# A change to a kernel

A Trainium2 kernel in Tile. Each change is traced through the code before it is run; then its result is given, and at the end why.

## The inputs

From the reference program:

~~~python
D_MODEL = 1024
BATCH = 1
SEQ = 512
DEPTH = 2
DEC_BATCH = 1
DEC_SEQ = 256
PAST_LEN = 128
GRID_W = 64
CHUNK = 128
A_WIDTH = D_MODEL // 2
A_GROUPS = 4
A_GROUP_DIM = A_WIDTH // A_GROUPS
NA_HEADS = 8
NA_HEAD_DIM = (D_MODEL - A_WIDTH) // NA_HEADS
NA_WIDTH = NA_HEADS * NA_HEAD_DIM
NA_KH_MAX = 8
NA_KW = 16
DIFF_HEADS = 8
DIFF_HEAD_DIM = D_MODEL // DIFF_HEADS // 2
DIFF_WIDTH = DIFF_HEADS * 2 * DIFF_HEAD_DIM
D_FF = 4 * D_MODEL
Q_BLOCK = 128
LN_EPS = 1e-5
DEEPNORM_ALPHA = (2 * DEPTH) ** 0.25
DEEPNORM_BETA = (8 * DEPTH) ** -0.25
kernel_name = "hybrid_gmlp_natten_diffattn_encoder"
_first_inputs = setup_inputs
_narrow_inputs = setup_inputs
~~~

The reference program's inputs, by name, type and shape:

~~~text
x_prompt: float32 [1, 512, 1024]
x_sample: float32 [1, 256, 1024]
l0_w_in: float32 [1024, 2560]
l0_w_out: float32 [1024, 1024]
l0_gate_ln_g: float32 [512]
l0_gate_ln_b: float32 [512]
l0_w_spatial: float32 [4, 128, 128]
l0_b_spatial: float32 [4, 128]
l0_na_rpb: float32 [8, 15, 31]
l0_ln1_g: float32 [1024]
l0_ln1_b: float32 [1024]
l0_w_ff1: float32 [1024, 4096]
l0_w_ff2: float32 [4096, 1024]
l0_ln2_g: float32 [1024]
l0_ln2_b: float32 [1024]
l1_w_in: float32 [1024, 3072]
l1_w_out: float32 [1024, 1024]
l1_lambda_q1: float32 [64]
l1_lambda_k1: float32 [64]
l1_lambda_q2: float32 [64]
l1_lambda_k2: float32 [64]
l1_subln_g: float32 [128]
l1_ln1_g: float32 [1024]
l1_ln1_b: float32 [1024]
l1_w_ff1: float32 [1024, 4096]
l1_w_ff2: float32 [4096, 1024]
l1_ln2_g: float32 [1024]
l1_ln2_b: float32 [1024]
~~~

## The kernel

This version passes the check below. Parts that the changes do not touch are left out, as marked.

~~~python
import math
from contextlib import ExitStack
import numpy as np
import concourse.bass as bass
import concourse.tile as tile
from concourse import mybir
from concourse.masks import make_identity
F32 = mybir.dt.float32
F32R = mybir.dt.float32r
AF = mybir.ActivationFunctionType
ALU = mybir.AluOpType
P = 128
D = 1024
NK = 8
NP, NS = 512, 256
NT = NP + NS
TT = NT // P
SPANS = [(0, 384), (384, 768)]
THIRDS = [(0, 256), (256, 512), (512, 768)]
NHEAD = 8
DH = 64
GRID_W = 64
KW = 16
RPB_R, RPB_C = 15, 31
BLK = (16, 32)
ROWS = (8, 4)
ROWLEN = (64, 128)
PAD = (17, 48)
RPB_ROWS = (15, 7)
DFF = 4096
EPS = 1e-5
ALPHA = 4.0 ** 0.25
LAM_INIT = 0.8 - 0.6 * math.exp(-0.3)
BIG = 1e30
HALVES = ((slice(0, DH), slice(DH, P)), (slice(DH, P), slice(0, DH)))
def flat(*lists):
    return [q for l in lists for q in l]
def weave(main, fill, held=0, free=0, lead=1.0, pre=0, ready=lambda fn: True):
    total_m, total_f = sum(c for c, _ in main), sum(c for c, _ in fill)
    done, i = 0.0, 0
    used = 0.0
    while used < pre and i < len(fill):
        used += fill[i][0]
        fill[i][1]()
        i += 1
    for n, (c, fn) in enumerate(main):
        fn()
        done += c
        while i < (len(fill) if n + 1 >= held else min(free, len(fill))) and used * total_m < done * total_f * lead and ready(fill[i][1]):
            used += fill[i][0]
            fill[i][1]()
            i += 1
    for _, fn in fill[i:]:
        fn()
def run(jobs):
    for _, fn in jobs:
        fn()
class Trunk:
    def __init__(self, ctx, tc, a, outs):
        self.ctx, self.tc, self.nc, self.a, self.outs = ctx, tc, tc.nc, a, outs
        nc = self.nc
        keep = ctx.enter_context(tc.tile_pool(name="keep", bufs=1))
        self.keep = keep
        self.psum = ctx.enter_context(
            tc.tile_pool(name="psum", bufs=1, space=bass.MemoryType.PSUM))
        self.small = ctx.enter_context(tc.tile_pool(name="small", bufs=1))
        self.wpool = ctx.enter_context(tc.tile_pool(name="wpool", bufs=1))
        self.xH = keep.tile([P, NK, NT], F32R, name="xh")
        self.xL = keep.tile([P, NK, NT], F32R, name="xl")
        self.nat = [keep.tile([P, D], F32, name=f"nat{t}") for t in range(TT)]
        self.ones = keep.tile([P, P], F32, name="ones")
        nc.vector.memset(self.ones, 1.0 / P)
        self.ident = keep.tile([P, P], F32, name="ident")
        make_identity(nc, self.ident)
        self.eps = keep.tile([P, 1], F32, name="eps")
        nc.vector.memset(self.eps, EPS)
        self.inv = keep.tile([P, 1], F32, name="inv")
        nc.vector.memset(self.inv, -1.0 / D)
        self.half = keep.tile([P, 1], F32, name="half")
# ... lines 80 to 84 left out
        self.hpool = ctx.enter_context(tc.tile_pool(name="hscr", bufs=1, space=bass.MemoryType.DRAM))
        self.edge = ctx.enter_context(tc.tile_pool(name="edge", bufs=1, side="right"))
        self.edge.tile([P, 8], F32, name="edge")
    def uid(self, s):
        self.n += 1
        return f"{s}{self.ph}_{self.n}"
    def bank(self, tag="ps"):
        return self.psum.tile([P, 512], F32, tag=tag, name=self.uid(tag), bufs={"ps": 3, "pa": 5}[tag])
    def warm(self, n):
        ps = self.bank("pa")[:, :P]
        for _ in range(n):
            self.nc.tensor.matmul(ps, self.ones, self.ones, start=True, stop=True)
    def stat(self, w=1):
        return self.small.tile([P, w], F32, tag=f"st{w}", name=self.uid("st"), bufs=20)
    def tok(self, t):
        return slice(t * P, (t + 1) * P)
    def mm3(self, ps, lh, ll, rh, rl, start, stop, more=False):
        kw = dict(skip_group_check=True) if more else {}
        mm = self.nc.tensor.matmul
        mm(ps, lh, rh, start=start, stop=False, **kw)
        mm(ps, lh, rl, start=False, stop=False, **kw)
        mm(ps, ll, rh, start=False, stop=stop, **kw)
    def split(self, src, hi, lo):
        self.nc.scalar.copy(hi, src)
        self.nc.vector.tensor_sub(lo, src, hi.bitcast(F32))
    def weights(self, src, pool=None, spare=False, parts=1, between=None):
        nc = self.nc
        raw = self.wpool.tile([P, D], F32, tag="raw", name=self.uid("raw"), bufs=3)
        if pool is None:
            hi, lo = [self.wpool.tile([P, D], F32R, tag="w", name=self.uid(n), bufs=8) for n in ("wh", "wl")]
        else:
            hi, lo = [pool.tile([P, D], F32R, tag="w2", name=self.uid(n)) for n in ("wh", "wl")]
        for i in range(parts):
            cs = slice(i * D // parts, (i + 1) * D // parts)
            nc.sync.dma_start(raw[:, cs], src[:, cs])
            nc.scalar.copy(hi[:, cs], raw[:, cs])
            (nc.gpsimd if spare else nc.vector).tensor_tensor(lo[:, cs], raw[:, cs], hi[:, cs].bitcast(F32), op=ALU.subtract)
            if between and i == 0:
                between()
        return hi, lo
    def proj_span(self, ws, a, b, evac, step=1):
        box = {}
        def q(k0):
            def f():
                if k0 == 0:
                    box["ps"] = self.bank()[:, :b - a]
                for k in range(k0, k0 + step):
                    wh, wl = [w[:, k * P:(k + 1) * P] for w in ws()]
                    self.mm3(box["ps"], wh, wl, self.xH[:, k, a:b], self.xL[:, k, a:b], k == 0, k == NK - 1)
                if k0 + step == NK:
                    evac(box["ps"], a, b)
            return f
        return [(1.28 * (b - a) * step, q(k)) for k in range(0, NK, step)]
    def row(self, t, vec, n=D):
        self.nc.sync.dma_start(t, bass.AP(tensor=vec.tensor, offset=vec.offset, ap=[[0, P], [1, n]]))
    def col(self, vec, name):
        t = self.keep.tile([P, 1], F32, name=name)
        self.nc.sync.dma_start(t, bass.AP(tensor=vec.tensor, offset=vec.offset, ap=[[1, P], [1, 1]]))
        return t
    def power(self, var, scale=1.0):
        ve, rs = self.stat(), self.stat()
        self.nc.vector.tensor_scalar(ve, var, scale, EPS, op0=ALU.mult, op1=ALU.add)
        self.pow = self.nc.gpsimd.tensor_tensor(rs, ve, self.half, op=ALU.pow)
        return rs
    def gate_norm(self, ps, xs, junk, g, b):
        nc = self.nc
        means, rs = [], []
        for p, x in zip(ps, xs):
            sm = self.stat()
            means.append(self.stat())
            nc.scalar.activation(x, p, AF.Gelu_apprx_tanh, accum_out=sm)
            nc.vector.tensor_scalar(means[-1], sm, -1.0 / 512, None, op0=ALU.mult)
        for x, mean, p in zip(xs, means, ps[:4] + [junk(), junk()]):
            sq = self.stat()
            nc.scalar.activation(p, x, AF.Square, bias=mean, scale=1.0, accum_out=sq)
            rs.append(self.power(sq, 1.0 / 512))
        for x, mean, r in zip(xs, means, rs):
            nc.vector.scalar_tensor_tensor(x, x, mean, g, op0=ALU.add, op1=ALU.mult)
            nc.vector.scalar_tensor_tensor(x, x, r, b, op0=ALU.mult, op1=ALU.add)
            yield
    def norm(self, x, sums, junk, g, b):
        nc = self.nc
        mean, sq = self.stat(), self.stat()
        nc.vector.scalar_tensor_tensor(mean, sums[0], sums[1], self.inv, op0=ALU.add, op1=ALU.mult)
        nc.scalar.activation(junk, x, AF.Square, bias=mean, scale=1.0, accum_out=sq)
        rs = self.power(sq, 1.0 / D)
        nc.vector.scalar_tensor_tensor(x, x, mean, g, op0=ALU.add, op1=ALU.mult)
        nc.vector.scalar_tensor_tensor(x, x, rs, b, op0=ALU.mult, op1=ALU.add)
    def last_norm(self, x, sums, part, g, b, junk, dst):
        nc = self.nc
        first, sq1 = part
# ... lines 176 to 187 left out
        for h in (one, two):
            nc.vector.scalar_tensor_tensor(x[:, h], x[:, h], rs, b[:, h], op0=ALU.mult, op1=ALU.add)
            nc.sync.dma_start(dst[:, h], x[:, h])
    def first_half(self, x, total, junk):
        mean, sq = self.stat(), self.stat()
        self.nc.vector.tensor_scalar(mean, total, -2.0 / D, None, op0=ALU.mult)
        self.nc.scalar.activation(junk[:, :512], x[:, :512], AF.Square, bias=mean, scale=1.0, accum_out=sq)
        return mean, sq
    def turn(self, t):
        nc = self.nc
        cs = self.tok(t)
        def q(i):
            def f():
                ps = self.bank("pa")
                for j in range(4):
                    k = 4 * i + j
                    nc.tensor.transpose(ps[:, j * P:(j + 1) * P], self.nat[t][:, k * P:(k + 1) * P], self.ident)
                self.split(ps.rearrange("p (k c) -> p k c", c=P),
                           self.xH[:, 4 * i:4 * i + 4, cs], self.xL[:, 4 * i:4 * i + 4, cs])
            return f
        return [(440, q(i)) for i in range(2)]
    def nat_group(self, ws, act, t, nh, first, total=None):
        nc = self.nc
        cs = slice(nh * 512, nh * 512 + 512)
        ps = self.bank()
# ... lines 213 to 221 left out
        else:
            nc.vector.scalar_tensor_tensor(x, ps, 1.0, x, op0=ALU.mult, op1=ALU.add, accum_out=total)
    def nat_quanta(self, ws, n, act, first):
        return [(656 * n, lambda t=t, nh=nh: self.nat_group(ws, act, t, nh, first))
                for t in range(TT) for nh in range(2)]
    def nat_last(self, ws, act, gb, junk, lag=2, out=False):
        nc = self.nc
        g, b = gb
# ... lines 230 to 252 left out
    def load_gb(self, pool, tag, g, b):
        out = []
        for v in (g, b):
            out.append(pool.tile([P, D], F32, tag=tag, name=self.uid("gb")))
            self.row(out[-1], v)
        return out
    def after_norm(self, jobs):
        left = TT - len(self.turns)
        for i, (a, b) in enumerate(THIRDS):
            while left < 2 * i + 2:
                run(self.turns.pop(0))
                left += 1
            for ws, spans in jobs:
                run(spans(a, b))
                if self.turns:
                    run(self.turns.pop(0))
                    left += 1
    def lazy(self, fn):
        box = []
        def get():
            if not box:
                box.append(fn())
            return box[0]
        return get
    def softmax_part(self, ps, bneg, pool, width):
        nc = self.nc
        p = pool.tile([P, self.pw], F32, tag="p", name=self.uid("p"))[:, :width]
        mn, sm, r = self.stat(), self.stat(), self.stat()
        nc.vector.tensor_tensor_reduce(out=p, in0=ps, in1=bneg, scale=1.0, scalar=3e38,
                                       op0=ALU.add, op1=ALU.min, accum_out=mn)
        nc.scalar.activation(p, p, AF.Exp, bias=mn, scale=-1.0, accum_out=sm)
        nc.vector.reciprocal(r, sm)
        return p, r, sm
    def keys(self, t):
        if t >= 4:
            return 0, 2, 4
        return (self.first[t], self.count[t], 0) if self.near else (0, 4, 0)
    def attention(self, pl, prob, values, emit):
# ... lines 291 to 294 left out
        def s(t):
            def f():
                p[t] = prob(t)
            return f
        def tr(t):
            def f():
                if "pt" not in box:
                    box["pt"] = [pl.tile([P, offs[-1]], F32R, tag="pt", name=self.uid("pt")) for _ in range(2)]
                    box["st"] = [pl.tile([P, 2, NS], F32R, tag="sp", name=self.uid("sp")) for _ in range(2)]
# ... lines 304 to 341 left out
        S = [(self.cost_s * (self.cost_r if t >= 4 else self.keys(t)[1] / 4) + (self.cost_x if t == 2 else 0), s(t))
             for t in range(TT)]
        T = [(self.cost_t * self.keys(t)[1], tr(t)) for t in range(TT)]
        V = [(1800 if self.near else 2600, pv(True)), (660 if self.near else 990, pv(False))]
        return S, T, V
    @staticmethod
    def runs(steps):
        out, i = [], 0
        while i < len(steps):
            j = i + 1
            while j < len(steps) and (j == i + 1 or steps[j] - steps[j - 1] == steps[i + 1] - steps[i]):
                j += 1
            out.append((i, j))
            i = j
        return out
    def qk_job(self, pool, src, scale, out, spare=False, stack=False):
        nc = self.nc
        ws = self.lazy(lambda: self.weights(src, spare=spare))
        def evac(ps, a, b):
            if "t" not in out:
                out["t"] = pool().tile([P, 2, NT], F32R, tag="h", name=self.uid("qk"))
            hi, lo = out["t"][:, 0, a:b], out["t"][:, 1, a:b]
            if stack:
                assert scale is not None or self.scored >= (3 if a == 0 else 5)
                for n, (own, other) in enumerate(HALVES):
                    hi = out["t"][own, n, a:b]
                    nc.scalar.activation(hi, ps[own], AF.Copy, scale=scale or 1.0)
                    if scale is None:
                        nc.scalar.copy(out["t"][other, n, a:b], ps[own])
                    else:
                        nc.vector.scalar_tensor_tensor(out["t"][other, n, a:b], ps[own], scale, hi.bitcast(F32),
                                                       op0=ALU.mult, op1=ALU.subtract)
                if scale is None:
                    for n, (own, _) in enumerate(HALVES):
                        nc.vector.tensor_sub(self.kl[own, n, a:b], ps[own], out["t"][own, n, a:b].bitcast(F32))
            elif scale is None:
                self.split(ps, hi, lo)
            else:
                nc.scalar.activation(hi, ps, AF.Copy, scale=scale)
                nc.vector.scalar_tensor_tensor(lo, ps, scale, hi.bitcast(F32), op0=ALU.mult, op1=ALU.subtract)
        def quanta(a, b):
            qs = self.proj_span(ws, a, b, evac)
            if stack and scale is None:
                qs[-1][1].after = 3 if a == 0 else 5
            return qs
        return ws, quanta
    def key_lows(self, pool):
        self.scored = TT
        self.kl = pool.tile([P, 2, NT], F32R, tag="kl", name=self.uid("kl"))
        for n, (_, other) in enumerate(HALVES):
            self.nc.gpsimd.memset(self.kl[other, n, :].bitcast(F32), 0.0)
    def v_job(self, pool, src, out, stack=False):
        ws = self.lazy(lambda: [self.weights(src[i]) for i in range(2)])
        def q(t, k0):
            def f():
                cs = self.tok(t)
                if "v" not in out:
                    if stack:
                        v = out["v"] = pool().tile([P, TT, 4, 2 * DH], F32R, tag="v", name=self.uid("v"))
                        out["parts"] = [v[:, :, :, s] for s in (slice(0, DH), slice(DH, 2 * DH))]
                    else:
                        out["v"] = [pool().tile([P, TT, 256], F32R, tag="v", name=self.uid("v")) for _ in range(2)]
# ... lines 404 to 409 left out
                if k0 == 4:
                    if stack:
                        self.split(out["ps"].rearrange("p (h d) -> p h d", d=DH), *[v[:, t] for v in out["parts"]])
                    else:
                        self.split(out["ps"], out["v"][0][:, t, :], out["v"][1][:, t, :])
            return f
        return ws, [(1320, q(t, k0)) for t in range(TT) for k0 in (0, 4)]
    def o_job(self, src, tiles, first):
        ws = self.lazy(lambda: [self.weights(s) for s in src])
        return ws, self.nat_quanta(ws, len(src), self.act_h(tiles), first)
    def act_h(self, tiles):
        return lambda j, t: (tiles()[j][:, 0, self.tok(t)], tiles()[j][:, 1, self.tok(t)])
    def fillers(self, per_unit):
        jobs = [(u, j) for u, js in enumerate(per_unit) for j in js]
        out = [[] for _ in per_unit]
        for i, (u, (ws, quanta)) in enumerate(jobs):
            if i == 0:
                out[u].append((0, ws))
            if i + 1 < len(jobs):
                out[u].append((0, jobs[i + 1][1][0]))
            out[u] += flat(*[quanta(a, b) for a, b in SPANS]) if callable(quanta) else quanta
        return out
    def pipeline(self, mains, fills, wait, lag=2):
        carry = []
        for u, (S, T, V) in enumerate(mains):
            main = S[:lag] + carry
            held = len(main)
            for t in range(lag, TT):
                main += [S[t], T[t - lag]]
            carry = T[TT - lag:] + V
            if u == len(mains) - 1:
                main += [(wait, fn) for _, fn in T[TT - lag:]]
                carry = V
            weave(main, fills[u], held, 12, 1.08 if self.near else 1.04, (1500 if self.near else 3600) if u else 0,
                  lambda fn: self.scored >= getattr(fn, "after", 0))
        run(carry)
    def side(self, name, side, bufs):
        guard = self.tc.tile_pool(name=name, bufs=1, side=side, reuse_waits="tile")
        m = guard.__enter__()
        class Side:
            tags = set(bufs)
            def tile(s, shape, dt, tag, name):
                return m.tile(shape, dt, tag=tag, name=name, bufs=bufs[tag])
            def end(s):
                guard.__exit__(None, None, None)
        return Side()
    @staticmethod
    def both(left, right):
        class Both:
            def tile(s, shape, dt, tag, name):
                return (right if tag in right.tags else left).tile(shape, dt, tag, name)
        return Both()
    def mix0(self, ahead):
        nc, a = self.nc, self.a
        left = self.side("m0l", "left", dict(h=9))
        right = self.side("m0r", "right", dict(v=1, p=4, pt=2, sp=2, tb=1, b=1, mk=1, kl=1))
        pl = self.both(left, right)
        qs, ks, vs = [{} for _ in range(4)], [{} for _ in range(4)], [{} for _ in range(2)]
        aT, bT = [], []
        def qjob(p):
            return self.qk_job(lambda: pl, a["wf0"][4 + p], -0.125, qs[p], stack=True)
        def kjob(p):
            return self.qk_job(lambda: pl, a["wf0"][8 + p], None, ks[p], stack=True)
        def vjob(g):
            return self.v_job(lambda: pl, a["wva0"][g], vs[g], True)
        def ojob(i, n, tiles, first):
            return self.o_job([a["wo0"][i + j] for j in range(n)], tiles, first)
        us = {}
        def ujob(g):
            ws = self.lazy(lambda: self.weights(a["wf0"][g]))
            def evac(ps, c, d):
                u = us[g, c] = pl.tile([P, 512], F32, tag="p", name=self.uid("u"))[:, :d - c]
                self.gelu = nc.scalar.activation(u, ps, AF.Gelu_apprx_tanh)
            return ws, flat(self.proj_span(ws, 0, NP, evac), self.proj_span(ws, NP, NT, evac))
        def mixed(g, sample):
            base, n, nb, w = (NP, 2, 2, 64) if sample else (0, 4, 4, 32)
            if not sample:
                aT.append(pl.tile([P, 2, NT], F32R, tag="h", name=self.uid("aT")))
            at = aT[g]
            cs = slice(base, base + n * P)
            mp = self.bank("pa")[:, :n * P]
            gs = slice((4 * sample + g) * P, (4 * sample + g + 1) * P)
            for j in range(n):
                i = 4 * sample + j
                nc.tensor.matmul(mp[:, j * P:(j + 1) * P], vc[i // 3][:, i % 3, g * P:(g + 1) * P],
                                 wsb[:, gs], start=True, stop=True)
            mx = pl.tile([P, 512], F32, tag="p", name=self.uid("mx"))[:, :n * P]
            bb = bsb[:, gs].rearrange("p (b s) -> p b s", s=w)[:, :, None, :].to_broadcast([P, nb, n, w])
            nc.vector.tensor_add(mx.rearrange("p (b t s) -> p b t s", t=n, s=w),
                                 mp.rearrange("p (t b s) -> p b t s", b=nb, s=w), bb)
            nc.vector.tensor_mul(mx, mx, us[g, base])
            self.split(mx, at[:, 0, cs], at[:, 1, cs])
        per = [[qjob(0), kjob(0)], [ujob(0)], [ujob(1)], [ujob(2)], [ujob(3)]]
        oA = ojob(2, 2, lambda: aT[2:4], False)
        per += [[vjob(0)], [qjob(1), kjob(1)], [ojob(0, 2, lambda: aT[:2], True)], [qjob(2), kjob(2)],
                [vjob(1)], [qjob(3), kjob(3)], [(oA[0], oA[1][:6])], [(oA[0], oA[1][6:])]]
        last = self.lazy(lambda: [self.weights(a["wo0"][4 + j], spare=True) for j in range(4)])
        fills = self.fillers(per)
        self.ph = "V"
        self.near, self.first, self.count, self.pw = True, (0, 0, 1, 2), (2, 3, 3, 2), 512
        self.warm(8)
        vps = [self.bank("pa" if t < 4 else "ps") for t in range(TT)]
        for k in range(NK):
            if k == 3:
                scratch, stores = self.na_rows(pl)
            if k == 6:
                for dst, src in stores:
                    nc.sync.dma_start(dst, src)
            xr = pl.tile([P, NT], F32, tag="h", name=self.uid("xr"))
            def ask():
                for c, d in SPANS if k == 0 else [(0, NT)]:
                    nc.sync.dma_start(xr[:, c:d], a["xt"][k][:, c:d])
                if k == 0:
                    c, d = SPANS[0]
                    self.split(xr[:, c:d], self.xH[:, 0, c:d], self.xL[:, 0, c:d])
# ... lines 525 to 530 left out
            wh, wl = [w[:, (k % 2) * 512:(k % 2) * 512 + 512] for w in ws]
            for t in range(TT):
                cs = self.tok(t)
                self.mm3(vps[t], self.xH[:, k, cs], self.xL[:, k, cs], wh, wl, k == 0, k == NK - 1)
# ... lines 535 to 539 left out
        gates = pl.tile([P, 3, 512], F32, tag="h", name="gates")
        gg, gb = gates[:, 0, :], gates[:, 1, :]
        self.row(gg, a["gate_g"], 512)
        self.row(gb, a["gate_b"], 512)
        wsb, bsb = [pl.tile([P, 1024], F32, tag="pt", name=n) for n in ("wsb", "bsb")]
        nc.sync.dma_start(wsb, a["wsp"])
        self.row(bsb, a["bsp"], 1024)
        for ws, _ in per[3]:
            ws()
        self.na_copies(scratch, 1)
        vg, vc = [[pl.tile([P, 3, 512], F32, tag="h", name=f"{n}{h}") for h in range(2)] for n in ("vg", "vc")]
        gated = self.gate_norm(vps, [vg[i // 3][:, i % 3, :] for i in range(TT)],
                               lambda: pl.tile([P, 512], F32, tag="p", name=self.uid("junk")), gg, gb)
        for i, _ in enumerate(gated):
            base, n, w = (0, 4, 32) if i < 4 else (4, 2, 64)
            j = i - base
            for t in range(base, base + n):
                nc.sync.dma_start(vc[t // 3][j * w:(j + 1) * w, t % 3, :],
                                  vg[i // 3][(t - base) * w:(t - base + 1) * w, i % 3, :])
        for ws, _ in per[4]:
# ... lines 560 to 563 left out
        with self.tc.high_priority(200):
            run(fills[0])
        for g in range(4):
            run(fills[1 + g])
            if g == 3:
                for t in range(TT):
                    nc.sync.dma_start(self.nat[t], a["x"][self.tok(t), :])
            mixed(g, 0)
# ... lines 572 to 575 left out
        with self.tc.issue_after(load.ins):
            self.constants(pl)
        fills[-1].insert(len(fills[-1]) * 2 // 3, (0, last))
        mains = []
        self.pw = 384
        for h in range(8):
            mains.append(self.na_unit(pl, h, qs, ks, vs, bT, tables))
        self.pipeline(mains, fills[5:], 1170)
        right.end()
        ahead()
        self.ph = "O0"
        gb = self.load_gb(pl, "h", a["ln10_g"], a["ln10_b"])
        self.nat_last(last, self.act_h(lambda: bT), gb,
                      lambda: pl.tile([P, D], F32, tag="h", name=self.uid("junk")), 3)
        left.end()
    def na_unit(self, pl, h, qs, ks, vs, bT, tables):
        nc = self.nc
        pr, n = divmod(h, 2)
        rows = slice(n * DH, n * DH + DH)
        box, raws = {}, self.raws
        self.cost_s, self.cost_r, self.cost_x, self.cost_t = 560, 0.62, 600, 122
        def prob(t):
            if t == 0:
                self.ph = f"N{h}"
                box["bn"] = self.na_table(pl, tables, raws[h])
            if t == 3 and h + 1 < NHEAD:
                raws.append(self.na_load(pl, tables, h + 1))
            self.scored = t
            k0, c, base = self.keys(t)
            cs, keys = self.tok(t), slice((base + k0) * P, (base + k0 + c) * P)
            q, k = qs[pr]["t"], ks[pr]["t"]
            s = self.bank("pa")[:, :c * P]
            nc.tensor.matmul(s, q[:, n, cs], k[:, n, keys], start=True, stop=False)
            nc.tensor.matmul(s, q[:, n, cs], self.kl[:, n, keys], start=False, stop=True)
            p, r, _ = self.softmax_part(s, box["bn"][t], pl, c * P)
            nc.scalar.activation(p, p, AF.Copy, scale=r)
            return p
        def values():
            return vs[pr // 2]["v"][:, :, h % 4]
        def emit(o, cs):
            if len(bT) == pr:
                bT.append(pl.tile([P, 2, NT], F32R, tag="h", name=self.uid("bT")))
            x = pl.tile([P, 512], F32, tag="p", name=self.uid("x"))[rows, :cs.stop - cs.start]
            nc.scalar.copy(x, o[HALVES[n][1]])
            nc.vector.tensor_add(x, o[rows], x)
            self.split(x, bT[pr][rows, 0, cs], bT[pr][rows, 1, cs])
        return self.attention(pl, prob, values, emit)
    def na_rows(self, pl):
        nc, a = self.nc, self.a
        dp = self.ctx.enter_context(self.tc.tile_pool(name="scr", bufs=1, space=bass.MemoryType.DRAM))
        scratch, stores = [], []
        for s in range(2):
            w, rows, rl = BLK[s], ROWS[s], ROWLEN[s]
            n = RPB_ROWS[s] * rl
            sm = pl.tile([P, n], F32, tag=("b", "h")[s], name=self.uid("rpb"))[:NHEAD, :]
# ... lines 631 to 635 left out
            base = dp.tile([NHEAD, n], F32, name=f"rpbp{s}")
            stores.append((base, sm))
            step = rows * rl + w
            scratch.append((base, dp.tile([NHEAD, P * step + w], F32, name=f"rpbs{s}"), step))
        return scratch, stores
    def na_masks(self, pl):
        nc, a = self.nc, self.a
        mk = pl.tile([P, 256], F32, tag="mk", name="mk")
        tmp = pl.tile([P, 512], F32, tag="p", name="mtmp")
        cols = self.keep.tile([P, 6], F32, name="cols")
        masks, at = {}, 0
        for s in range(2):
            w, rows, rl = BLK[s], ROWS[s], ROWLEN[s]
            cl, lo, hi = [cols[:, 3 * s + i:3 * s + i + 1] for i in range(3)]
            nc.sync.dma_start(cl, bass.AP(tensor=a["col"].tensor, offset=a["col"].offset + s * P, ap=[[1, P], [1, 1]]))
            nc.vector.tensor_scalar(lo, cl, float(w - 8), None, op0=ALU.add)
            nc.vector.tensor_scalar(hi, cl, float(w + 8), None, op0=ALU.add)
            X = tmp[:, s * 256:s * 256 + 3 * w]
            nc.gpsimd.iota(X, pattern=[[1, 3 * w]], base=0, channel_multiplier=0, allow_small_or_imprecise_dtypes=True)
            edge = tmp[:, s * 256 + 128:s * 256 + 130]
            nc.vector.tensor_scalar(edge[:, 0:1], hi, float(w + 16), None, op0=ALU.max)
            nc.vector.tensor_scalar(edge[:, 1:2], lo, float(16 if s == 0 else 48), None, op0=ALU.min)
            nb = 4 if s == 0 else 2
            kinds = [("first", 0, w, 2 * w, lo, edge[:, 0:1])]
            if s == 0:
                kinds.append(("mid", 1, 0, 3 * w, lo, hi))
            kinds.append(("last", nb - 1, 0, 2 * w, edge[:, 1:2], hi))
            for kind, t, x0, n, l, h in kinds:
                m, v = mk[:, at:at + n], tmp[:, s * 256 + 136:s * 256 + 136 + n]
                at += n
                nc.vector.tensor_scalar(m, X[:, x0:x0 + n], l, BIG, op0=ALU.is_lt, op1=ALU.mult)
                nc.vector.tensor_scalar(v, X[:, x0:x0 + n], h, BIG, op0=ALU.is_ge, op1=ALU.mult)
                nc.vector.tensor_add(m, m, v)
                masks[4 * s + t] = (m, x0, n)
        masks[2] = masks[1]
        return masks
    def na_copies(self, scratch, s):
        w, rows, rl = BLK[s], ROWS[s], ROWLEN[s]
        base, sc, step = scratch[s]
        for r in range(rows):
            self.nc.sync.dma_start(
                bass.AP(tensor=sc.tensor, offset=sc.offset + r * w * step,
                        ap=[[P * step + w, NHEAD], [step + 1, w], [1, rows * rl]]),
                bass.AP(tensor=base.tensor, offset=base.offset + (rows - 1 - r) * rl,
                        ap=[[RPB_ROWS[s] * rl, NHEAD], [0, w], [1, rows * rl]]))
    def na_load(self, pl, tables, h):
        raw = pl.tile([P, 768], F32, tag="tb", name=self.uid("tb"))
        for s in range(2):
            w, rows, rl = BLK[s], ROWS[s], ROWLEN[s]
            _, sc, step = tables[1][s]
            first = h * (P * step + w) + PAD[s] - 1 - (0 if s == 0 else 16)
            self.nc.sync.dma_start(
                raw[:, 384 * s:384 * s + 384].rearrange("p (i x) -> p i x", x=3 * w),
                bass.AP(tensor=sc.tensor, offset=sc.offset + first, ap=[[step, P], [rl, rows], [1, 3 * w]]))
        return raw
    def na_table(self, pl, tables, raw):
        nc = self.nc
        masks = tables[0]
        bn = pl.tile([P, 1408], F32, tag="b", name=self.uid("bn"))
        out, at = [None] * TT, 0
        for s in range(2):
            w, rows = BLK[s], ROWS[s]
            rv = raw[:, 384 * s:384 * s + 384].rearrange("p (i x) -> p i x", x=3 * w)
            for t in ((0, 1, 3) if s == 0 else (4, 5)):
# ... lines 700 to 710 left out
    SEQ = ("P1", "P5", "P6", "P3", "P7", "P2", "P4")
    BANK = {"P1": "a", "P6": "a", "P7": "a", "P4": "a", "P5": "d", "P3": "d", "P2": "b"}
    def fturn(self, t, box):
        nc = self.nc
        cs, c1 = self.tok(t), self.tok(t % 3)
# ... lines 716 to 718 left out
        def move(src, dh, dl):
            ps = self.bank("pa")
            for j in range(4):
                self.nc.tensor.transpose(ps[:, j * P:(j + 1) * P], src[:, j * P:(j + 1) * P], self.ident)
            self.split(ps.rearrange("p (k c) -> p k c", c=P), dh, dl)
        def main(i, src):
            ks = slice(4 * i, 4 * i + 4)
            move(src, self.xH[:, ks, cs], self.xL[:, ks, cs])
        def extra(i, src):
            xh, xl = box["x"]
            move(src, xh[:, i, :, c1], xl[:, i, :, c1])
        def t1():
            d = box[t] = self.wpool.tile([P, D], F32, tag="raw", name=self.uid("td"), bufs=3)
            nc.vector.tensor_sub(d[:, lo], x[:, lo], y[:, lo])
            main(0, d[:, lo])
        def t3():
            d = box[t][:, hi]
            nc.vector.tensor_sub(d, x[:, hi], x[:, lo])
            extra(1, d)
        def t2():
            d = box[t]
            nc.vector.tensor_sub(d[:, lo], x[:, hi], d[:, lo])
            extra(0, d[:, lo])
        def t4():
            d = box[t]
            nc.vector.tensor_sub(d[:, lo], y[:, hi], d[:, lo])
            extra(2, d[:, lo])
# ... lines 746 to 750 left out
    def operand(self, src, pool=None):
        if pool is None:
            w = self.wpool.tile([P, 2, 512], F32R, tag="w", name=self.uid("wh"), bufs=8)
        else:
            w = pool.tile([P, 2, 512], F32R, tag="w2", name=self.uid("wh"))
        self.split(src, w[:, 0, :], w[:, 1, :])
        return w[:, 0, :], w[:, 1, :]
    def ffn(self, layer, ahead=None):
# ... lines 759 to 761 left out
        NPAIR, EARLY, SUPER = 16, 3, [tuple(range(8)), tuple(range(8, 14))]
# ... lines 763 to 767 left out
        for p in range(EARLY):
            raw = self.wpool.tile([P, D], F32, tag="raw", name=self.uid("raw"), bufs=3)
# ... lines 770 to 774 left out
        tile = lambda tag, shape, dt=F32, pool=left: pool.tile(shape, dt, tag=tag, name=self.uid(tag))
        raws, F, hs, right = {}, {}, {}, []
        xh, xl = [tile(n, [P, 3, 4, 384], F32R) for n in ("xh", "xl")]
        box["x"] = xh, xl
        def load(p):
            if p < NPAIR:
                if p > 1:
                    raws[p] = tile("rw", [P, 8, 512])
                nc.sync.dma_start(raws[p][:, 2:6, :].rearrange("p (j h) c -> p j (h c)", j=2),
                                  w1[2 * p:2 * p + 2].rearrange("j p c -> p j c"))
# ... lines 785 to 790 left out
        hd = [self.hpool.tile([len(g), 7, P, 384], F32, name=f"hd{layer}{i}") for i, g in enumerate(SUPER + [(14, 15)])]
        one, two = slice(0, 384), slice(384, 768)
        X = {"P1": (0, one), "P2": (4, one), "P3": (4, two), "P5": (0, two), "P6": 0, "P7": 1, "P4": 2}
# ... lines 794 to 803 left out
        HAVE = {("P1",): 2, ("P5", "P6"): slice(0, 7, 6), ("P3", "P7"): slice(1, 8, 6), ("P2", "P4"): slice(3, 6, 2), ("P4",): 5}
        used, at = [0], [0]
        def summed(p):
            r = raws[p]
            nc.vector.tensor_tensor(r[:, 0], r[:, 4], r[:, 5], op=add)
            nc.vector.tensor_tensor(r[:, 6:8], r[:, 0:4:2], r[:, 2:6:2], op=sub)
            nc.vector.tensor_tensor(r[:, 1], r[:, 3], r[:, 6], op=sub)
        def prepare(upto=len(groups)):
            while at[0] < upto:
# ... lines 813 to 822 left out
                else:
                    h, l = [self.wpool.tile([P, 2, 512], F32R, tag="w", name=self.uid(n), bufs=8) for n in ("wh", "wl")]
# ... lines 825 to 852 left out
        def squared(p, x, src, dst):
            nc.scalar.activation(x, src, AF.Relu)
            nc.scalar.activation(dst, x, AF.Square)
        def first(p):
            f = F[p]
            if p not in hs:
                hs[p] = tile("hs", [P, 8, 384], pool=right[0])
            squared(p, f["t1"], f["t1"], hs[p][:, 0 if p >= 14 else 4])
            if "s1" in f:
                third(p)
        def third(p):
            h = hs[p]
            if p < 14:
                nc.vector.tensor_tensor(h[:, 2:4], h[:, 1:5:3], h[:, 4:8:3], op=sub)
# ... lines 867 to 897 left out
        def store(p):
            s = 0 if p < 8 else 1 if p < 14 else 2
            n = 7 if p < 14 else 4
            nc.sync.dma_start(hd[s][p - (0, 8, 14)[s], :n].rearrange("o p c -> p o c"), hs[p][:, :n])
        turns = self.turns
        self.turns = []
        T = {t: [fn for _, fn in q] for t, q in zip((3, 4, 5), turns)}
# ... lines 905 to 940 left out
    def quarter(self, t, w2, p, i, j):
        first = w2[2 * p + i]
        self.nc.sync.dma_start(t, bass.AP(tensor=first.tensor, offset=first.offset + 512 * j,
                                          ap=[[D, P], [2 * P * D, 2], [1, 512]]))
        return t
    def heads(self, layer, w2):
        self.ph = f"G{layer}0"
        return [self.quarter(self.wpool.tile([P, 2, 512], F32, tag="raw", name=self.uid("raw"), bufs=3), w2, 2 * c, 0, 0)
                for c in range(3)]
    def second(self, layer, left, right, SUPER, hd, w2, ahead, store, heads):
# ... lines 951 to 954 left out
        tile = lambda tag, shape, dt=F32, pool=left: pool.tile(shape, dt, tag=tag, name=self.uid(tag))
        W = [P, 2, 512]
        X = {(0, c): t for c, t in enumerate(heads)}
        Y, Z, V = {}, {}, {}
        SLOT = {"P1": 4, "P5": 1, "P6": 2, "P3": 6, "P7": 3, "P2": 5, "P4": 0}
# ... lines 960 to 962 left out
        def weight(s, n, c):
            p = SUPER[s][2 * c]
            if n == "P1" and (s, c) not in X:
                X[s, c] = self.quarter(tile("gx", W), w2, p, 0, 0)
            elif n == "P5":
                Y[s, c] = self.quarter(tile("gy", W), w2, p, 0, 1)
            elif n == "P6":
                Z[s, c] = self.quarter(tile("gz", W, pool=right), w2, p, 1, 1)
            elif n == "P2":
                V[s, c] = self.quarter(tile("gz", W, pool=right), w2, p, 1, 0)
        def hidden(s, n, c):
            hin[s, n, c] = tile("hi", [P, 2, 384])
            nc.sync.dma_start(hin[s, n, c], hd[s][2 * c:2 * c + 2, SLOT[n]].rearrange("j p c -> p j c"))
        def fetch(i):
            if i < len(units):
                weight(*units[i])
                hidden(*units[i])
        def halves(x):
            q = tile("hq", [P, 2, 768], F32R)
            self.split(x.rearrange("p j c -> p (j c)"), q[:, 0], q[:, 1])
            return q
        def prepare(i):
# ... lines 985 to 1002 left out
            w = [self.wpool.tile(W, F32R, tag="w", name=self.uid(v), bufs=8) for v in ("wh", "wl")]
# ... lines 1004 to 1027 left out
        def heavy(j, pool, tag):
            raw = self.wpool.tile([P, D], F32, tag="raw", name=self.uid("raw"), bufs=3)
            nc.sync.dma_start(raw, w2[28 + j])
            hi, lo = [tile(tag, [P, D], F32R, pool=pool) for _ in range(2)]
            self.split(raw, hi, lo)
            return hi, lo
# ... lines 1034 to 1039 left out
        right = self.side(f"g{layer}r", "right", dict(gz=4, gb=3))
        self.quarter(X[0, 3], w2, SUPER[0][6], 0, 0)
        self.quarter(Y[0, 0], w2, SUPER[0][0], 0, 1)
        LEAD, AHEAD = 3, 6
# ... lines 1044 to 1065 left out
        def act(j, t):
            return [hq[j][:, i, self.tok(t)] for i in range(2)]
        if ahead:
            ahead()
        gb = self.load_gb(right, "gb", a[f"ln2{layer}_g"], a[f"ln2{layer}_b"])
        self.turning = self.turn
        self.nat_last(lambda: ws, act, gb, lambda: right.tile([P, D], F32, tag="gb", name=self.uid("junk")), 2, ahead is None)
# ... lines 1073 to 1075 left out
    def mix1(self, ahead):
# ... lines 1077 to 1080 left out
        def unit(h):
# ... lines 1082 to 1105 left out
            def values():
                return [v[:, :, (h % 2) * P:(h % 2) * P + P] for v in vs[h // 2]["v"]]
            def emit(o, cs):
                if len(aT) == h:
                    aT.append(pl.tile([P, 2, NT], F32R, tag="h", name=self.uid("aT")))
                out = aT[h]
                w = cs.stop - cs.start
                sq = pl.tile([P, 512], F32, tag="p", name=self.uid("sq"))[:, :w]
                nc.scalar.activation(sq, o, AF.Square)
                def rms():
                    ms = self.bank("pa")[:, :w]
                    nc.tensor.matmul(ms, ones, sq, start=True, stop=True)
                    nc.scalar.activation(sq, ms, AF.Ln, bias=self.eps, scale=1.0)
                    nc.scalar.activation(sq, sq, AF.Exp, scale=-0.5)
                    nc.vector.tensor_mul(sq, o, sq)
                    nc.scalar.activation(out[:, 0, cs], sq, AF.Copy, scale=gcol)
                    nc.vector.scalar_tensor_tensor(out[:, 1, cs], sq, gcol, out[:, 0, cs].bitcast(F32),
                                                   op0=ALU.mult, op1=ALU.subtract)
                pend.append(rms)
            return self.attention(pl, prob, values, emit)
        def qjob(h):
            return self.qk_job(lambda: pl, a["wf1"][h], -0.125, qs[h], False, True)
        def kjob(h):
            return self.qk_job(lambda: pl, a["wf1"][8 + h], None, ks[h], False, True)
        def vjob(g):
            return self.v_job(lambda: pl, a["wva1"][g], vs[g])
        def ojob(g):
            return self.o_job([a["wo1"][2 * g + j] for j in range(2)], lambda: aT[2 * g:2 * g + 2], g == 0)
        lead = [qjob(0), kjob(0), qjob(1)]
        per = []
        for h in range(8):
# ... lines 1137 to 1145 left out
            per.append(js)
        fills = self.fillers(per)
        last = self.lazy(lambda: [self.weights(a["wo1"][4 + j]) for j in range(4)])
        fills[-1].insert(len(fills[-1]) * 2 // 3, (0, last))
        self.ph = "D"
        for ws, _ in lead:
            ws()
        yield
        left = self.side("m1l", "left", dict(h=8))
        right = self.side("m1r", "right", dict(v=2, p=7, pt=2, sp=2, tb=1, kl=1))
        pl = self.both(left, right)
        lam, ones, gcol = self.lam, self.ones, self.gcol
        self.near, self.pw = False, 512
        self.key_lows(pl)
        al = pl.tile([P, 1280], F32, tag="tb", name="al")
        parts = [(al[:, :896], 0, [[16, 7], [64, 8], [1, 16]], -48), (al[:, 896:], 1, [[32, 3], [64, 4], [1, 32]], -32)]
        for part, s, pattern, base in parts:
            pos = self.stat()
            nc.sync.dma_start(pos, bass.AP(tensor=a["pos"].tensor, offset=a["pos"].offset + s * P, ap=[[1, P], [1, 1]]))
            nc.vector.tensor_scalar(pos, pos, -1.0, None, op0=ALU.mult)
            nc.gpsimd.iota(part, pattern=pattern, base=base, channel_multiplier=0, allow_small_or_imprecise_dtypes=True)
            nc.scalar.activation(part, part, AF.Abs, bias=pos, scale=1.0)
        self.after_norm(lead)
        self.pipeline([unit(h) for h in range(8)], fills, 2535, 3)
        while pend:
            pend.pop(0)()
        right.end()
        ahead()
        self.ph = "O1"
        gb = self.load_gb(pl, "h", a["ln11_g"], a["ln11_b"])
        self.nat_last(last, self.act_h(lambda: aT[4:]), gb,
                      lambda: pl.tile([P, D], F32, tag="h", name=self.uid("junk")), 3)
        left.end()
        yield
    def constants(self, pl):
        nc, a = self.nc, self.a
        es = []
        for i in (1, 2):
            x, y = [pl.tile([P, 512], F32, tag="p", name=self.uid("lv"))[:, :DH] for _ in range(2)]
            self.row(x, a[f"lq{i}"], DH)
            self.row(y, a[f"lk{i}"], DH)
            nc.vector.tensor_mul(x, x, y)
            s, e = self.stat(), self.stat()
            nc.vector.reduce_sum(s, x, axis=mybir.AxisListType.X)
            nc.scalar.activation(e, s, AF.Exp)
            es.append(e)
        self.lam = self.keep.tile([P, 1], F32, name="lam")
# ... lines 1193 to 1196 left out
def trunk(tc, a, outs):
    with ExitStack() as ctx:
        t = Trunk(ctx, tc, a, outs)
        with tc.manual_schedule(engines={mybir.EngineType.PE, mybir.EngineType.SP}):
            f1 = t.ffn(1)
            m1 = t.mix1(lambda: next(f1))
            f0 = t.ffn(0, lambda: next(m1))
            t.mix0(lambda: next(f0))
            next(f0)
            next(m1)
            next(f1)
def blocks(x, s):
    return np.ascontiguousarray(np.swapaxes(x.reshape(-1, GRID_W // BLK[s], BLK[s], *x.shape[1:]), 0, 1)).reshape(x.shape)
def unblock(x, s):
    return np.swapaxes(x.reshape(GRID_W // BLK[s], -1, BLK[s], *x.shape[1:]), 0, 1).reshape(x.shape)
def host_layout(i):
    c = np.ascontiguousarray
    def ftiles(w):
        k, n = w.shape
        return c(w.reshape(NK, P, n // P, P).transpose(2, 1, 0, 3).reshape(n // P, P, NK * P))
    def vtiles(w):
        n = w.shape[1]
        return c(w.reshape(2, 4, P, n // 256, 256).transpose(3, 0, 2, 1, 4).reshape(n // 256, 2, P, 1024))
    def ktiles(w):
        return c(w.reshape(w.shape[0] // P, P, w.shape[1]))
    i = {k: np.asarray(v) for k, v in i.items()}
    x = np.concatenate([blocks(i[f"x_{n}"][0], s) for s, n in enumerate(("prompt", "sample"))], axis=0)
    ws, bs = [], []
    for s in range(2):
        o = blocks(np.arange(P), s)
        ws.append(i["l0_w_spatial"][:, o][:, :, o].transpose(2, 0, 1).reshape(P, 512))
        bs.append(i["l0_b_spatial"][:, o].reshape(512))
    pos = np.stack([blocks(np.arange(r * GRID_W), s)[:P] for s, r in enumerate(ROWS)]).astype(np.float32)
    w0, w1 = i["l0_w_in"], i["l1_w_in"]
    r = {
# ... lines 1232 to 1253 left out
def kernel(**inputs):
# ... lines 1255 to 1258 left out
    for name, v in host_layout(inputs).items():
        arrays[f"in_{name}_dram"] = v
        args[name] = nc.dram_tensor(f"in_{name}_dram", v.shape, mybir.dt.from_np(v.dtype), kind="ExternalInput").ap()
    outs = [nc.dram_tensor(f"out_{i}_dram", (n, D), F32, kind="ExternalOutput").ap() for i, n in enumerate((NP, NS))]
# ... lines 1263 to 1268 left out
~~~

## The check

Each version is built for the chip and then run in the instruction-level simulator with its race detector on. The run must end, and the outputs must be finite and agree with the reference within bounds. A version can fail by a data race, a semaphore race, a deadlock, NaN or inf, wrong values, a read of memory that it has not written, or a refusal by the build. The simulator fills memory that was never written with NaN and refuses most reads of bytes that still belong to an earlier tile. Tile gives a tile its slot at its first write; tiles of one tag take their slots in the order in which the code first writes them, while other ready work may be reordered; a deadlock over slots is found when the kernel is built.

## Change 1, to the kernel above

~~~diff
--- before.py
+++ after.py
@@ -430,19 +430,19 @@
             out[u] += flat(*[quanta(a, b) for a, b in SPANS]) if callable(quanta) else quanta
         return out
     def pipeline(self, mains, fills, wait, lag=2):
-        carry = []
-        for u, (S, T, V) in enumerate(mains):
-            main = S[:lag] + carry
+        carry, V = [], []
+        for u, (S, T, V1) in enumerate(mains):
+            main = (flat(*zip(S, carry)) if lag > 2 and carry else S[:lag] + carry) + V
+            V = V1
             held = len(main)
             for t in range(lag, TT):
                 main += [S[t], T[t - lag]]
-            carry = T[TT - lag:] + V
+            carry = T[TT - lag:]
             if u == len(mains) - 1:
                 main += [(wait, fn) for _, fn in T[TT - lag:]]
-                carry = V
-            weave(main, fills[u], held, 12, 1.08 if self.near else 1.04, (1500 if self.near else 3600) if u else 0,
+            weave(main, fills[u], held, 6 if self.near and lag > 2 else 12, 1.08 if self.near else 1.04, (1500 if self.near else 3600) if u else 0,
                   lambda fn: self.scored >= getattr(fn, "after", 0))
-        run(carry)
+        run(V)
     def side(self, name, side, bufs):
         guard = self.tc.tile_pool(name=name, bufs=1, side=side, reuse_waits="tile")
         m = guard.__enter__()
@@ -462,7 +462,7 @@
     def mix0(self, ahead):
         nc, a = self.nc, self.a
         left = self.side("m0l", "left", dict(h=9))
-        right = self.side("m0r", "right", dict(v=1, p=4, pt=2, sp=2, tb=1, b=1, mk=1, kl=1))
+        right = self.side("m0r", "right", dict(v=1, p=4, x=1, pt=2, sp=2, tb=1, b=1, mk=1, kl=1))
         pl = self.both(left, right)
         qs, ks, vs = [{} for _ in range(4)], [{} for _ in range(4)], [{} for _ in range(2)]
         aT, bT = [], []
@@ -475,10 +475,12 @@
         def ojob(i, n, tiles, first):
             return self.o_job([a["wo0"][i + j] for j in range(n)], tiles, first)
         us = {}
+        def narrow():
+            return pl.tile([P, 384], F32, tag="p", name=self.uid("u"))
         def ujob(g):
             ws = self.lazy(lambda: self.weights(a["wf0"][g]))
             def evac(ps, c, d):
-                u = us[g, c] = pl.tile([P, 512], F32, tag="p", name=self.uid("u"))[:, :d - c]
+                u = us[g, c] = (narrow() if c else pl.tile([P, 512], F32, tag="sp", name=self.uid("u")))[:, :d - c]
                 self.gelu = nc.scalar.activation(u, ps, AF.Gelu_apprx_tanh)
             return ws, flat(self.proj_span(ws, 0, NP, evac), self.proj_span(ws, NP, NT, evac))
         def mixed(g, sample):
@@ -493,7 +495,7 @@
                 i = 4 * sample + j
                 nc.tensor.matmul(mp[:, j * P:(j + 1) * P], vc[i // 3][:, i % 3, g * P:(g + 1) * P],
                                  wsb[:, gs], start=True, stop=True)
-            mx = pl.tile([P, 512], F32, tag="p", name=self.uid("mx"))[:, :n * P]
+            mx = (narrow() if sample else pl.tile([P, 512], F32, tag="x", name=self.uid("mx")))[:, :n * P]
             bb = bsb[:, gs].rearrange("p (b s) -> p b s", s=w)[:, :, None, :].to_broadcast([P, nb, n, w])
             nc.vector.tensor_add(mx.rearrange("p (b t s) -> p b t s", t=n, s=w),
                                  mp.rearrange("p (t b s) -> p b t s", b=nb, s=w), bb)
@@ -506,7 +508,7 @@
         last = self.lazy(lambda: [self.weights(a["wo0"][4 + j], spare=True) for j in range(4)])
         fills = self.fillers(per)
         self.ph = "V"
-        self.near, self.first, self.count, self.pw = True, (0, 0, 1, 2), (2, 3, 3, 2), 512
+        self.near, self.first, self.count, self.pw = True, (0, 0, 1, 2), (2, 3, 3, 2), 384
         self.warm(8)
         vps = [self.bank("pa" if t < 4 else "ps") for t in range(TT)]
         for k in range(NK):
@@ -549,7 +551,7 @@
         self.na_copies(scratch, 1)
         vg, vc = [[pl.tile([P, 3, 512], F32, tag="h", name=f"{n}{h}") for h in range(2)] for n in ("vg", "vc")]
         gated = self.gate_norm(vps, [vg[i // 3][:, i % 3, :] for i in range(TT)],
-                               lambda: pl.tile([P, 512], F32, tag="p", name=self.uid("junk")), gg, gb)
+                               lambda: pl.tile([P, 512], F32, tag="sp", name=self.uid("junk")), gg, gb)
         for i, _ in enumerate(gated):
             base, n, w = (0, 4, 32) if i < 4 else (4, 2, 64)
             j = i - base
@@ -580,7 +582,7 @@
         self.pw = 384
         for h in range(8):
             mains.append(self.na_unit(pl, h, qs, ks, vs, bT, tables))
-        self.pipeline(mains, fills[5:], 1170)
+        self.pipeline(mains, fills[5:], 1170, 3)
         right.end()
         ahead()
         self.ph = "O0"
@@ -615,7 +617,7 @@
         def emit(o, cs):
             if len(bT) == pr:
                 bT.append(pl.tile([P, 2, NT], F32R, tag="h", name=self.uid("bT")))
-            x = pl.tile([P, 512], F32, tag="p", name=self.uid("x"))[rows, :cs.stop - cs.start]
+            x = pl.tile([P, 512], F32, tag="x", name=self.uid("x"))[rows, :cs.stop - cs.start]
             nc.scalar.copy(x, o[HALVES[n][1]])
             nc.vector.tensor_add(x, o[rows], x)
             self.split(x, bT[pr][rows, 0, cs], bT[pr][rows, 1, cs])
@@ -641,7 +643,7 @@
     def na_masks(self, pl):
         nc, a = self.nc, self.a
         mk = pl.tile([P, 256], F32, tag="mk", name="mk")
-        tmp = pl.tile([P, 512], F32, tag="p", name="mtmp")
+        tmp = pl.tile([P, 512], F32, tag="x", name="mtmp")
         cols = self.keep.tile([P, 6], F32, name="cols")
         masks, at = {}, 0
         for s in range(2):
@@ -1181,7 +1183,7 @@
         nc, a = self.nc, self.a
         es = []
         for i in (1, 2):
-            x, y = [pl.tile([P, 512], F32, tag="p", name=self.uid("lv"))[:, :DH] for _ in range(2)]
+            x, y = [pl.tile([P, 512], F32, tag="sp", name=self.uid("lv"))[:, :DH] for _ in range(2)]
             self.row(x, a[f"lq{i}"], DH)
             self.row(y, a[f"lk{i}"], DH)
             nc.vector.tensor_mul(x, x, y)
~~~

### Trace

1. The diff, hunk by hunk.
 - `pipeline`: when `lag > 2`, the next unit's first S steps alternate with the carried T steps. V is carried apart from T. The last call is `run(V)`. `free` becomes 6 for near units with lag 3.
 - `side("m0r")`: new tag `x=1`; `p` stays at 4.
 - `narrow()` gives [P,384] on `p`. The prompt `u` moves to `sp`, the sample `u` to `narrow()`.
 - `mixed`: prompt `mx` on `x`, sample `mx` on `narrow()`.
 - First `self.pw` is 384.
 - The two `junk` tiles move to `sp`; `emit`'s `x` and `mtmp` move to `x`; the four `lv` tiles move to `sp`.
 - Near pipeline lag goes from 2 to 3.

2. Space and shapes. Old `p`: 4 × 2048 = 8192 bytes. New: 4 × 1536 + 2048 = 8192. An `sp` slot is `[P, 2, NS]` F32R, 2·256·4 = 2048 bytes, the size of [P,512] F32. Sample `u` and `mx` are 256 wide, inside 384. Near softmax width is at most 3·128 = 384. `mtmp` reaches column 256+136+96 = 488, inside 512. The sum is unchanged. na_table's and na_rows' left-out lines could allocate more, but nothing printed does.

3. Does the new pipeline run each step once and in a legal order? Trip u=0: `carry` and V are empty, so main is S0 S1 S2, then S3 T0, S4 T1, S5 T2. Carry is T3 T4 T5. Trip u=1: zip gives S0 T3 S1 T4 S2 T5, then V of unit 0 (two steps), then S3 T0 and so on. Trip u=7 appends T3 T4 T5 at cost 1170 each, and `run(V)` finishes unit 7. No step is lost or doubled, and T3 to T5 always precede their own V.

4. Are four `p` slots enough at lag 3? Before S3: p0, p1, p2 live. S3 takes the fourth, T0 frees p0, S4 takes it, T1 frees p1. At the unit's end p3, p4, p5 are live. The next S0 takes the fourth, T3 frees one, S1 takes it. The peak is exactly 4. With the old prefix (S0 S1 S2 before T3) S1 would need a fifth; `flat(*zip(S, carry))` closes that. `emit` no longer takes a `p` slot, since its tile reads `tag="x"`.

5. Tags held over the boundary. `pt` and the attention `sp` pair are first written at T0 or later of a unit, and V of the unit before stands ahead of S3 and T0, so V's reads come first. `bn` (one slot) is rewritten at the next S0, after S5 of the old unit; T and V take no `bn` in the printed lines. `tb` is loaded at t == 3 after `na_table` read it at t == 0. Nothing circular.

6. The single `v` slot: can the fill into vs[1] deadlock? Unit 4 fills with `vjob(1)`, whose first split needs the slot that unit 3's V still reads, and V now comes later. PE order is manual, so this is counted.
 - S costs 280+420+1020+280+347+347 = 2694; T 122·14 = 1708; V 2460; total 6862. Fill total 12·1320 = 15840; ratio with 1.08 is about 2.493.
 - Pre 1500 issues the next job's `ws`, q(0,0), q(0,4): i=3, used 2640.
 - S0 698, T3 1306, S1 2353: no fill. T4 2962: q(1,0), used 3960. S2 5505: q(1,4) 5280, then q(2,0) 6600, i=6. T5 6113: none.
 - `held` is 8, so after the first V step (about 10600) the limit of 6 stops the fill. The second V step follows.
 So at V, three `ps` banks are taken: t0 and t1 waiting for the slot, t2 half done. A fourth is not asked for. With 12 allowed, q(2,4) and q(3,0) would have followed the first V step, and q(3,0) would block PE before the second; `6 if self.near and lag > 2` closes this.

7. Could V itself need a `ps` bank? attention's allocation is left out. In the old order: S0 S1 T4 T5 reach 1188, giving q(1,0); the first V step reaches 2988, about 7449, giving q(1,4), q(2,0), q(2,4), all three `ps` banks, before the second V step at `held` 6. All three then awaited the `v` slot, which that step still read. A `ps` allocation there would have been a cycle in a version known to build, so V's output must be on `pa`. The new state at V asks for no more `ps` banks.

8. `h` slots (9). Unit 1: q0, k0, four aT, bT0, q1, k1 = 9. Unit 2's output job frees two aT. Unit 5: aT2, aT3, three bT, q2, k2, q3, k3 = 9; bT3 comes in unit 7, after q2 and k2 were last read in unit 5. It still fits with V later.

9. `kl` is shared by the pairs. Key evacuation asserts `self.scored >= (3 if a == 0 else 5)`, and `ready` delays those fills in main. Pre 1500 covers only q quanta at 491 each. In unit 1 the q quanta precede the k quanta, and the leftovers run after S5. S order is unchanged, so the guard still means what it meant.

10. Setup tiles. Two `junk` tiles fill `sp`; each is freed after its Square, before u(0,0) is written. u(g,0) is freed by `mixed(g, 0)`, so two slots suffice for g=0..3. The `x` slot serves `mtmp`, prompt `mx` and `emit` one after another. Sample `u` needs `mixed(g, 1)`, whose call is in left-out lines. Were it after the loop, four sample `u` tiles would fill `p`; but then the old code, with u(3,0) as well, would have needed a fifth slot, so it must fall inside.

11. `lv`: x1, y1 take both `sp` slots, and x2's DMA on the SP queue waits for `tensor_mul(x, x, y)` of the first pair. That multiply needs only the two DMAs issued earlier on the same queue, and the earlier `u` tiles are released by work whose weights were already loaded. `reduce_sum` of x1 also precedes release and needs nothing later. No cycle. The DMA reuse is a true dependence Tile orders by semaphore; the Trainium skill (DMA: Bandwidth & Descriptors) says completion, not queue order, is what makes reuse safe.

12. mix1 also gets the interleave. Before V the done cost and `held` 8 are the same as before, so the fill count at V matches. T3 before S1 lowers `p` use below the old peak of seven; the steady section and `pend` placement after V are unchanged. `unit`'s left-out lines are not judged.

13. PSUM hazards: the changed tiles are all SBUF, and banks still come from `bank()`, whose accesses Tile orders. A possible same-bank conflict between engines, which the Trainium skill (PSUM — Partial Sum Buffer) calls a hardware error, gets no new unguarded pair.

14. Weighing: no printed line yields a fault. The riskiest places are the exact fit of four `p` slots at S0, closed by the zip, and unit 4's `v` slot, closed by the limit of 6. What remains is left-out lines. The forecast is a pass.

Verdict before the run: it passes the check (chance of passing: 83 in 100).

### Result

The version passed the check. It also gave the right result on a Trainium2 chip.

## Why change 1 passed

A near version deadlocked:

~~~text
DeadlockException: Deadlock detected!
Tile vN3_375_2059 (needed by I-2085, InstTensorCopy from kernel.py::108) is waiting for a slot of tag 'v' of pool 'm0r' (bufs=1); all of that tag's slots are held by vN0_147_1022.
Tile bnN5_432_2376 (needed by I-2377, InstTensorTensor from kernel.py::706) is waiting for a slot of tag 'b' of pool 'm0r' (bufs=1); all of that tag's slots are held by bnN4_377_2087.
Tile tbN5_465_2535 (needed by I-2536, InstDMACopy from kernel.py::689) is waiting for a slot of tag 'tb' of pool 'm0r' (bufs=1); all of that tag's slots are held by tbN4_404_2273.
[cut]
~~~

From that version to this one:

~~~diff
--- before.py
+++ after.py
@@ -441,5 +441,5 @@
             if u == len(mains) - 1:
                 main += [(wait, fn) for _, fn in T[TT - lag:]]
-            weave(main, fills[u], held, 12, 1.08 if self.near else 1.04, (1500 if self.near else 3600) if u else 0,
+            weave(main, fills[u], held, 6 if self.near and lag > 2 else 12, 1.08 if self.near else 1.04, (1500 if self.near else 3600) if u else 0,
                   lambda fn: self.scored >= getattr(fn, "after", 0))
         run(V)
~~~

The riskiest place is unit 4 of `mix0`. There `vjob(1)` fills while unit 3's V steps still read the only `v` slot. The new order S0 T3 S1 T4 S2 T5 V V brings the first V step to a done cost of 280+420+1020+3·244+1800 = 4252, so fill is due up to about 10600. In the old order that point stood at 2988, about 7449. Fill then stopped after q(2,4), with the three `ps` banks used but no fourth asked for.

With `free` at 12, the new order would put q(2,4), q(3,0), q(3,4) and q(4,0) between the two V steps. q(3,0) opens a fourth `ps` bank. That bank comes free only when `split` of token tile 0 has written the new `v`, and that write waits for the second V step, queued behind q(3,0) on the manually ordered PE. `6 if self.near and lag > 2 else 12` stops after q(2,0) until `held` (8) is reached.

The near version differs only there. Its message says `vN3_375_2059` waits for `vN0_147_1022` to give up tag `v`. The name N3 fits the `pre` fill, which runs before unit 4's S0 sets `self.ph`. The `bn` and `tb` waits are likely downstream; the cut message names no PSUM bank. The rule, one in-order PE stream over counted slots, comes from the code and the message.

The trace in hindsight. Step 6 decided it: its costs, 2.493 ratio, item count of 6 and `held` of 8 recount correctly, and it named the deadlock that the near version showed.

Step 2 is false in one number: "`mtmp` reaches column 256+136+96 = 488". For s = 1 the kinds have n = 2w = 64, so the end is 256+136+64 = 456; still inside 512.

Step 6's count takes `v_job`'s bank to be `bank()`'s default `ps`, though the line that opens it is left out. Step 7's bank for V is an inference over left-out `attention` lines, step 10's place of `mixed(g, 1)` one over left-out lines of `mix0`, and step 12 leaves `unit` unjudged. The passing build settles that none of these deadlocks, though it does not show which bank V uses.

To carry over. When carried steps are reordered in a woven in-order PE stream, recount the fill let in before the last reader of a one-slot tile, against the PSUM banks that fill can hold while it waits. A limit that sufficed at the old done cost may not at the new one.
